# A change to a kernel

A Trainium2 kernel in Tile. Each change is traced through the code before it is run; then its result is given, and at the end why.

## The inputs

From the reference program:

~~~python
D_MODEL = 1024
BATCH = 1
SEQ = 512
DEPTH = 1
D_MIX = 2 * D_MODEL
SSD_WIDTH = D_MIX // 2
SSD_HEAD_DIM = 64
SSD_HEADS = SSD_WIDTH // SSD_HEAD_DIM
SSD_GROUPS = 2
SSD_HPG = SSD_HEADS // SSD_GROUPS
SSD_STATE = 128
SSD_CONV = 5
SSD_CHUNK = 64
XBC_WIDTH = SSD_WIDTH + 2 * SSD_GROUPS * SSD_STATE
HG_WIDTH = D_MIX - SSD_WIDTH
HG_EXPAND = 128
HG_HEADS = HG_WIDTH // HG_EXPAND
HG_DK = HG_EXPAND
HG_DV = HG_WIDTH // HG_HEADS
HG_CHUNK = 32
D_FF = 4 * D_MODEL
N_MOD = 6
EPS = 1e-6
LB_FLOOR = 1e-30
IN_SIZES = (SSD_WIDTH, XBC_WIDTH, SSD_HEADS, HG_WIDTH, HG_WIDTH, HG_WIDTH, HG_WIDTH, HG_WIDTH)
D_IN_PROJ = sum(IN_SIZES)
IN_SPLITS = tuple(np.cumsum(IN_SIZES)[:-1].tolist())
kernel_name = "hybrid_ssd_hgrn2_adaln_encoder"
_first_inputs = setup_inputs
_narrow_inputs = setup_inputs
~~~

The reference program's inputs, by name, type and shape:

~~~text
x: float32 [1, 512, 1024]
c: float32 [1, 1024]
ada_w: float32 [1, 1024, 6144]
ada_b: float32 [1, 6144]
norm_mix_w: float32 [1, 1024]
norm_mlp_w: float32 [1, 1024]
w_in: float32 [1, 1024, 7696]
conv_w: float32 [1, 5, 1536]
conv_b: float32 [1, 1536]
dt_bias: float32 [1, 2, 16]
a_log: float32 [1, 2, 16]
d_skip: float32 [1, 16]
ssd_norm_w: float32 [1, 1024]
hg_lower_bounds: float32 [2, 1, 1024]
hg_norm_w: float32 [1, 128]
w_out: float32 [1, 2048, 1024]
w_up: float32 [1, 1024, 4096]
w_down: float32 [1, 4096, 1024]
final_norm_w: float32 [1024]
~~~

## The kernel

This version passes the check below. Parts that the changes do not touch are left out, as marked.

~~~python
from contextlib import ExitStack
import numpy as np
import concourse.bass as bass
import concourse.tile as tile
from concourse import mybir
from concourse._compat import with_exitstack
F32 = mybir.dt.float32
F32R = mybir.dt.float32r
U8 = mybir.dt.uint8
AF = mybir.ActivationFunctionType
ALU = mybir.AluOpType
MULT, ADD, SUB, MIN, MAX = ALU.mult, ALU.add, ALU.subtract, ALU.min, ALU.max
PSUM = bass.MemoryType.PSUM
P = 128
T = 512
NT = 4
D = 1024
KD = 8
EPS = 1e-6
O_Z, O_X, O_B, O_DT, O_Q, O_FF, O_FB, O_I, O_G = 0, 1024, 2048, 2560, 2576, 3600, 4624, 5648, 6672
NLEV = 5
def cap(t, off, dims):
    return bass.AP(t.tensor, t.offset + off, [list(t.ap[0])] + dims)
def run_all(gen):
    for _ in gen:
        pass
class Bg:
    def __init__(self):
# ... lines 29 to 42 stand in the diff
    def drain(self):
        while self.gens:
            run_all(self.gens.pop(0))
# ... lines 46 to 53 left out
):
    nc = tc.nc
    V, A, G, PE = nc.vector, nc.scalar, nc.gpsimd, nc.tensor
    x2d = x.rearrange("o t d -> (o t) d")
    out2d = out.rearrange("o t d -> (o t) d")
    w_in2 = w_in.rearrange("o k n -> (o k) n")
    w_out2 = w_out.rearrange("o k n -> (o k) n")
    w_up2 = w_up.rearrange("o k n -> (o k) n")
    w_down2 = w_down.rearrange("o k n -> (o k) n")
# ... lines 63 to 69 stand in the diff
    ypool = ctx.enter_context(tc.tile_pool(name="ypool", bufs=1))
    actp = ctx.enter_context(tc.tile_pool(name="actp", bufs=1))
    sus = ExitStack()
    sup = sus.enter_context(tc.tile_pool(name="startup", bufs=1, side="right"))
    cnt = [0]
    def nm(s):
        cnt[0] += 1
        return f"{s}_{cnt[0]}"
    def psum(tag):
        bufs = {"mm": 3, "sc": 2, "tr": 2, "y": 1}[tag]
        return ps.tile([P, 512], F32, tag=tag, name=nm("ps_" + tag), bufs=bufs)
    def tmp():
# ... lines 82 to 92 stand in the diff
            a = a.rearrange("a b n -> (a b n)")
        elif len(a.shape) == 2:
            a = a.rearrange("a n -> (a n)")
# ... lines 96 to 120 stand in the diff
    nc.scalar.dma_start(out=crow[12:72, :], in_=conv_w.rearrange("o k (r n) -> (o k r) n", n=P))
    masks = const([P, NLEV + 1, P], "masks", U8)
    mraw = sup.tile([P, NLEV + 1, P], F32, tag="mraw", name="mraw")
    nc.scalar.dma_start(out=mraw, in_=cmask)
    G.tensor_copy(out=masks, in_=mraw)
    ones = const([P, P], "ones")
    G.memset(ones, 1.0)
    epsc = const([P, 1], "epsc")
    G.memset(epsc, EPS)
    dtb = const([P, 32], "dtb")
    alg = const([P, 32], "alg")
    dsk = const([P, 16], "dsk")
# ... lines 133 to 138 stand in the diff
    PE.transpose(out=pt[:, :P], in_=vrow, identity=ident)
# ... lines 140 to 182 stand in the diff
    su_tags = ["mm", "mm", "mm", "sc", "sc", "y"]
    su_ps = [psum(t) for t in su_tags]
    amod = const([P, 16], "amod")
    def su_h(kc):
# ... lines 187 to 194 stand in the diff
            PE.matmul(out=pa[32 * j:32 * j + 32, :256], lhsT=cz[:, k, :], rhs=av[:, k].rearrange("p a n -> p (a n)"),
                      start=k < 4, stop=k >= 4)
        sa = sup.tile([P, 256], F32, tag="sa", name=nm("sa"), bufs=2)
        V.tensor_copy(out=sa, in_=pa[:, :256])
        pm = psum("tr")
        for j in range(2):
            PE.matmul(out=pm[:, j:j + 1], lhsT=sa[:, j * P:(j + 1) * P], rhs=ones[:, 0:1], start=True, stop=True)
# ... lines 202 to 213 stand in the diff
        hi, lo = su_h(kc)
        for j in range(6):
            o, f, l = su_ps[j], kc == 0, kc == KD - 1
            wh, wl = hi[:, j * P:(j + 1) * P], lo[:, j * P:(j + 1) * P]
# ... lines 218 to 220 left out
    pt = psum("tr")
    PE.transpose(out=pt[:, :P], in_=crow, identity=ident)
    V.tensor_copy(out=cv, in_=pt[:, :P])
    def ada_acc(acc, av, k):
        sc_ = cact[:, k:k + 1]
        if k == 0:
# ... lines 227 to 232 stand in the diff
    V.tensor_tensor(out=lbe, in0=lbx, in1=lbx, op=SUB)
    A.activation(lbe, lbe, AF.Exp)
    V.reciprocal(out=lbs[:, 0, :], in_=lbe)
    V.tensor_tensor(out=lbe, in0=lbe, in1=lbs[:, 0, :], op=MULT)
    V.tensor_tensor(out=lbe, in0=lbe, in1=lbe, op=SUB)
    V.tensor_scalar(out=lbs[:, 0, :], in0=lbe, scalar1=1e-30, scalar2=None, op0=MAX)
    V.tensor_scalar(out=lbs[:, 1, :], in0=lbe, scalar1=-1.0, scalar2=1.0, op0=MULT, op1=ADD)
# ... lines 240 to 244 left out
    hg_y = ypool.tile([P, NT, D], F32, tag="hg_y", name="hg_y")
    hg_ssq = const([P, NT, 8], "hg_ssq")
    hgs = ExitStack()
    hg = hgs.enter_context(tc.tile_pool(name="hg", bufs=1))
    ssds = ExitStack()
    yps = ExitStack()
    sp = ssds.enter_context(tc.tile_pool(name="ssd", bufs=1, side="right", reuse_waits="tile"))
    xs = ypool.tile([P, NT, D], F32, tag="xs", name="xs")
    bn = sp.tile([P, 2, NT, P], F32, tag="bn", name="bn")
    ct = sp.tile([P, 2, T], F32, tag="ct", name="ct")
    cb = sp.tile([P, 2, NT, P], F32, tag="cb", name="cb")
# ... lines 256 to 260 left out
        A.copy(out=xp[:, 2:514], in_=pp)
        acc = tmp()[:, :T]
        def w(k):
            return cv[:, 12 + k * 12 + ch:13 + k * 12 + ch]
        V.tensor_scalar(out=acc, in0=xp[:, 0:T], scalar1=w(0), scalar2=cv[:, ch:ch + 1], op0=MULT, op1=ADD)
# ... lines 266 to 272 left out
        V.tensor_tensor(out=acc, in0=acc, in1=sig, op=MULT)
        pt = psum("tr")
        for tt in range(NT):
# ... lines 276 to 287 left out
        for cc in range(NT):
            s = slice(cc * P, (cc + 1) * P)
            PE.matmul(out=pc[:, s], lhsT=bt[:, s], rhs=ct[:, g, s], start=True, stop=True)
        A.copy(out=cb[:, g, :, :], in_=pc.rearrange("p (c n) -> p c n", n=P))
        prod = tmp()[:, :T]
        V.tensor_tensor(out=prod, in0=bt, in1=ct[:, g, :], op=MULT)
        pd = psum("tr")
        for cc in range(NT):
            PE.matmul(out=pd[:, cc:cc + 1], lhsT=prod[:, cc * P:(cc + 1) * P], rhs=ones[:, 0:1], start=True, stop=True)
        V.tensor_copy(out=cbd[:, g, :], in_=pd[:, :NT])
    def split(raw, nk, ncols, lo_eng=None):
        n = nk * ncols
        hi = wp.tile([P, 1088], F32R, tag="hi", name=nm("hi"))[:, :n].rearrange("p (k n) -> p k n", n=ncols)
        lo = wp.tile([P, 1088], F32R, tag="lo", name=nm("lo"))[:, :n].rearrange("p (k n) -> p k n", n=ncols)
        A.copy(out=hi, in_=raw)
        (lo_eng or V).tensor_tensor(out=lo, in0=raw, in1=hi.bitcast(F32), op=SUB)
        return hi, lo
    def unit_load(src, cols, k0=0):
# ... lines 306 to 312 stand in the diff
                r = (k0 + hf * 4) * P
                nc.sync.dma_start(out=v[:, :, o:o + n], in_=src[r:r + 4 * P, c0_:c0_ + n].rearrange("(k p) n -> p k n", p=P))
                o += n
            halves.append(v)
# ... lines 317 to 320 left out
    def mm_T(w, j, rh, rl, nk=8, pst=None, n0=0, n=T):
        o = pst if pst is not None else psum("mm")
        for k in range(nk):
            hi, lo = w[k // 4]
            wh, wl = hi[:, k % 4, j * P:(j + 1) * P], lo[:, k % 4, j * P:(j + 1) * P]
            PE.matmul(out=o[:, n0:n0 + n], lhsT=wh, rhs=rh[:, k, n0:n0 + n], start=k == 0, stop=False)
            PE.matmul(out=o[:, n0:n0 + n], lhsT=wh, rhs=rl[:, k, n0:n0 + n], start=False, stop=False)
            PE.matmul(out=o[:, n0:n0 + n], lhsT=wl, rhs=rh[:, k, n0:n0 + n], start=False, stop=k == nk - 1)
        return o
    def mm_N(w, tt, lh, ll, o, ncols, nk=8):
# ... lines 331 to 339 left out
    bgh, bgs = Bg(), Bg()
    dtr = sp.tile([P, NT, 16], F32, tag="dtr", name="dtr")
    def small(name):
        return sp.tile([P, 2, NT, 16], F32, tag=name, name=name)
    epre, wst, dec, off = small("epre"), small("wst"), small("dec"), small("off")
    coef = sp.tile([P, NT, 16], F32, tag="coef", name="coef")
    cdr = dram.tile([2, NT, 16, P], F32, tag="cdr", name="cdr")
    dts = {}
    def ssd_decays():
# ... lines 349 to 353 left out
        A.activation(sb, sb, AF.Exp, scale=-1.0)
        A.activation(alg, alg, AF.Exp)
        V.tensor_scalar(out=dt, in0=sb, scalar1=1.0, scalar2=None, op0=ADD)
        V.tensor_scalar(out=sc_, in0=dt, scalar1=-1.0, scalar2=None, op0=ADD)
        V.tensor_tensor(out=sb, in0=sb, in1=sc_, op=SUB)
        V.reciprocal(out=sc_, in_=dt)
        V.tensor_tensor(out=sb, in0=sb, in1=sc_, op=MULT)
# ... lines 361 to 367 stand in the diff
        A.activation(sb, dt, AF.Ln)
        pc = psum("tr")
        af = sa[:, 0].rearrange("p c h -> p (c h)")
# ... lines 371 to 373 left out
        PE.matmul(out=pc[:, 256:384], lhsT=ones, rhs=sa.rearrange("p d c h -> p (d c h)"), start=True, stop=True)
        fl = lambda t: t.rearrange("p d c h -> p (d c h)")
        V.tensor_copy(out=fl(sc_), in_=pc[:, 0:128])
# ... lines 377 to 379 left out
        V.tensor_tensor(out=wst, in0=wst, in1=dt, op=MULT)
        V.tensor_tensor(out=off, in0=sc_, in1=sb, op=SUB)
        pt = psum("tr")
        PE.transpose(out=pt[:, :P], in_=fl(sc_), identity=ident)
# ... lines 384 to 396 stand in the diff
            prev = None
            for cc in order:
                nxt = cc + 1 if d == 0 else cc - 1
                s = sp.tile([P, 512], F32, tag=f"st{d}{nxt}", name=nm("st"))
# ... lines 401 to 406 left out
                if prev is None:
                    A.copy(out=s, in_=pp)
                else:
                    V.tensor_tensor(out=s.rearrange("p (h q) -> p h q", q=64), in0=prev.rearrange("p (h q) -> p h q", q=64),
                                    in1=dec[:, d, cc, hs].unsqueeze(2).broadcast_to([P, 8, 64]), op=MULT)
# ... lines 412 to 460 stand in the diff
        if "K2" not in hs_:
            hs_["K2"] = hg.tile([P, 2, T], F32, tag=f"K2{hd % 2}", name=nm("K2"))
            hs_["T"] = hg.tile([P, 2, T], F32, tag=f"T0{hd % 2}", name=nm("T0"))
        K2, T0 = hs_["K2"], hs_["T"]
        A.activation(K2[:, d, :], pf, AF.Sigmoid, scale=-1.0)
        sg = tmp()[:, :T]
# ... lines 467 to 471 left out
    def hg_head(hd, hs_, vt_):
        q, K2, T0 = hs_["q"], hs_["K2"], hs_["T"]
        Q2 = hg.tile([P, 2, T], F32, tag="Q2", name=nm("Q2"))
        V.scalar_tensor_tensor(out=Q2[:, 1, :], in0=q, scalar=oml(0, hd), in1=T0[:, 1, :], op0=MULT, op1=MULT)
        V.scalar_tensor_tensor(out=Q2[:, 0, :], in0=q, scalar=oml(1, hd), in1=T0[:, 0, :], op0=MULT, op1=MULT)
        kd = tmp()[:, :T]
        V.tensor_scalar(out=kd, in0=K2[:, 0, :], scalar1=oml(0, hd), scalar2=None, op0=MULT)
        V.scalar_tensor_tensor(out=kd, in0=K2[:, 1, :], scalar=oml(1, hd), in1=kd, op0=MULT, op1=ADD)
        at = hg.tile([P, NT, P], F32, tag="at", name=nm("at"))
        pd = psum("sc")
        for cc in range(NT):
# ... lines 483 to 489 stand in the diff
            nb = P // (2 * m)
            n = T // m
            pl = psum("sc")
            if lv < 6:
# ... lines 494 to 519 left out
            tn = hg.tile([P, 3, n // 2], F32, tag=f"T{lv + 1}", name=nm("T"))
            ns = 3 if lv > 0 else 2
            V.tensor_tensor(out=tn[:, :ns, :], in0=cap(tcur, 0, [[n, ns], [2, n // 2]]), in1=cap(tcur, 1, [[n, ns], [2, n // 2]]), op=MULT)
# ... lines 523 to 529 stand in the diff
            for j in range(3):
# ... lines 531 to 537 stand in the diff
            pt = psum("tr")
            for j in range(3):
                cc = j if half == 0 else 1 + j
                PE.matmul(out=pt[:, j * P:(j + 1) * P], lhsT=kt[:, 3 * half + j, :], rhs=vh[:, cc, :], start=True, stop=True)
            A.copy(out=S[:, 3 * half:3 * half + 3, :], in_=pt[:, :384].rearrange("p (c n) -> p c n", n=P))
        for cc in (1, 2):
            V.scalar_tensor_tensor(out=S[:, cc, :], in0=S[:, cc - 1, :], scalar=tcur[:, 1, cc:cc + 1], in1=S[:, cc, :], op0=MULT, op1=ADD)
# ... lines 545 to 551 stand in the diff
            ops = [(at[:, cc, :], vh[:, cc, :])]
            if cc > 0:
                ops.append((Q2[:, 1, s], S[:, cc - 1, :]))
# ... lines 555 to 558 left out
        scr = tmp()
        for cc in range(NT):
            A.activation(scr[:, cc * P:(cc + 1) * P], py[:, cc * P:(cc + 1) * P], AF.Square, accum_out=hg_ssq[:, cc, hd:hd + 1])
# ... lines 562 to 568 stand in the diff
        V.tensor_tensor(out=hg_y[:, 2 * pair:2 * pair + 2, pr * 256:(pr + 1) * 256], in0=pg.rearrange("p (c n) -> p c n", n=256),
                        in1=sg.rearrange("p (c n) -> p c n", n=256), op=MULT)
    def hg_norm(h0, n):
        r = const([P, NT, 8], "hg_r")
        rr = r[:, :, h0:h0 + n]
        A.activation(rr, hg_ssq[:, :, h0:h0 + n], AF.Sqrt, scale=1.0 / P, bias=epsc)
        V.reciprocal(out=rr, in_=rr)
# ... lines 576 to 592 stand in the diff
            vpair[arg] = v
            if arg == 0:
# ... lines 595 to 600 left out
            else:
                for pair in range(2):
                    o = psum("mm")
# ... lines 604 to 609 stand in the diff
                for i in range(2):
                    mm_N(w, 2 * pair + i, hh, hl, o[:, i * 256:(i + 1) * 256], 256)
                (z_evac if kind == "z" else g_evac)(arg, pair, o)
                mid()
        elif kind == "x":
# ... lines 615 to 617 left out
            if arg == 1:
                ssdg[0] = ssd_group(0); bgs.add(ssdg[0])
            if arg == 3:
# ... lines 621 to 628 stand in the diff
                    hs_["q"] = hg_q_evac(hd, o)
                    hs_["gen"] = hg_head(hd, hs_, vpair[hd // 2])
                    bgh.add(hs_["gen"])
# ... lines 632 to 634 left out
    def hparts(kind, pr):
        a, b = 2 * pr, 2 * pr + 1
        return {"h0": (("ff", a), ("fb", a)), "h1": (("q", a), ("ff", b)), "h2": (("fb", b), ("q", b))}[kind]
# ... lines 638 to 648 stand in the diff
        if k in ("h0", "h1", "h2"):
            return [(cols[w_] + hd * P, P) for w_, hd in hparts(k, a)]
# ... lines 651 to 654 left out
    def split_half(u, hf):
        halves, ncols = u
        return split(halves[hf], 4, ncols)
    loaded = unit_load(w_in2, ucols(seq[0]))
    w = [split_half(loaded, 0), split_half(loaded, 1)]
    for i, u in enumerate(seq):
        nw = []
# ... lines 662 to 742 stand in the diff
    def gated_add(pso, t0, nt, cs, gt):
        ncol = cs.stop - cs.start
        tg = tmp()[:, :nt * ncol].rearrange("p (c n) -> p c n", n=ncol)
        V.tensor_tensor(out=tg, in0=pso.rearrange("p (c n) -> p c n", n=ncol),
                        in1=gt[:, cs].unsqueeze(1).broadcast_to([P, nt, ncol]), op=MULT)
        xv = x1[:, t0:t0 + nt, cs]
        V.tensor_tensor(out=xv, in0=xv, in1=tg, op=ADD)
# ... lines 750 to 755 left out
        PE.matmul(out=o, lhsT=wh, rhs=rh, start=f, stop=False)
        PE.matmul(out=o, lhsT=wh, rhs=rl, start=False, stop=False)
        PE.matmul(out=o, lhsT=wl, rhs=rh, start=False, stop=l)
    accs = [psum(t) for t in ("mm", "mm", "mm", "y")]
    for i in range(0, 16, 2):
        hi, lo = split(load_w(w_out2, korder[i], 2, 0, 512), 2, 512)
        for kk in range(2):
# ... lines 763 to 769 stand in the diff
    for i in range(0, 16, 4):
        hi, lo = split(load_w(w_out2, korder[i], 4, 512, 256), 4, 256)
        for kk in range(4):
            k = korder[i + kk]
# ... lines 774 to 780 stand in the diff
    wl_ = []
    for i in range(0, 16, 4):
        raw = load_w(w_out2, korder[i], 4, 768, 256)
        hi = wo.tile([P, 4, 256], F32R, tag="hi", name=nm("wohi"))
        lo = wo.tile([P, 4, 256], F32R, tag="lo", name=nm("wolo"))
        A.copy(out=hi, in_=raw)
        V.tensor_tensor(out=lo, in0=raw, in1=hi.bitcast(F32), op=SUB)
        wl_.append((hi, lo))
    xn2 = ypool.tile([P, NT, D], F32, tag="xs", name="xn2")
# ... lines 790 to 793 left out
        V.tensor_tensor(out=rs2[:, tt:tt + 1], in0=ssq2[:, 0, tt:tt + 1], in1=ssq2[:, 1, tt:tt + 1], op=ADD)
# ... lines 795 to 797 left out
    g_hi, g_lo = m_hi[0], m_lo[0]
    for tt in range(NT):
        row_head(tt, 768)
    for tt in range(NT):
# ... lines 802 to 809 left out
        for q in range(2):
            pt = psum("tr")
# ... lines 812 to 821 left out
            A.copy(out=gh, in_=hv)
            V.tensor_tensor(out=g_lo[:, 4 * q:4 * q + 4, tt * P:(tt + 1) * P], in0=hv, in1=gh.bitcast(F32), op=SUB)
    wos.close()
# ... lines 825 to 831 stand in the diff
    def mload(u):
        if u[0] == "up":
# ... lines 834 to 839 stand in the diff
        nw = []
# ... lines 841 to 872 stand in the diff
                for tt in range(NT):
                    o = psum("mm")
# ... lines 875 to 879 left out
                break
            for pair in range(2):
                o = psum("mm")
# ... lines 883 to 892 stand in the diff
def _constants():
    i = np.arange(P)
    p_, t_ = i[:, None], i[None, :]
    cmat = np.stack([p_ == t_, p_ <= t_, p_ >= t_, p_ > t_, p_ < t_], axis=1).astype(np.float32)
    xr = p_ ^ t_
    lv = [(xr >= (1 << l)) & (xr < (2 << l)) for l in range(NLEV)] + [p_ > t_]
    return {"cmat": cmat, "cmask": np.stack(lv, axis=1).astype(np.float32)}
def kernel(**inputs):
# ... lines 901 to 904 left out
    data = {name: np.ascontiguousarray(inputs[name]) for name in _INS}
    data.update(_constants())
    for name, a in data.items():
        arrays[f"in_{name}_dram"] = a
        args.append(nc.dram_tensor(f"in_{name}_dram", a.shape, mybir.dt.from_np(a.dtype), kind="ExternalInput").ap())
    for i, (shape, dtype) in enumerate(_OUTS):
        args.append(nc.dram_tensor(f"out_{i}_dram", shape, mybir.dt.from_np(np.dtype(dtype)), kind="ExternalOutput").ap())
# ... lines 912 to 915 left out
~~~

## The check

Each version is built for the chip and then run in the instruction-level simulator with its race detector on. The run must end, and the outputs must be finite and agree with the reference within bounds. A version can fail by a data race, a semaphore race, a deadlock, NaN or inf, wrong values, a read of memory that it has not written, or a refusal by the build. The simulator fills memory that was never written with NaN and refuses most reads of bytes that still belong to an earlier tile. Tile gives a tile its slot at its first write; tiles of one tag take their slots in the order in which the code first writes them, while other ready work may be reordered; a deadlock over slots is found when the kernel is built. The race detector takes semaphore waits and drains, with what follows from them, as order. Queue order serves between TensorE's matmuls and transposes, except in the row-tile case below; on another engine it does not order a compute instruction's write after an earlier compute instruction's read, whatever the distance. It also counts as data races, when nothing orders them, two engines on one PSUM bank and 32-partition quadrant, reads included; two matmuls from different row tiles of one tiling mode into one bank and quadrant; and two Pool instructions in which different Q7 cores both read or both write the same 16 partitions, the cores being counted from each operand's start partition. A wait on an engine's compute instruction covers its earlier compute instructions. Most reads of SBUF or PSUM bytes last written under another tensor's name are refused, padding included.

## Change 1, to the kernel above

~~~diff
--- before.py
+++ after.py
@@ -29,14 +29,13 @@
         self.gens = []
     def add(self, gen):
         self.gens.append(gen)
-    def step(self, n=1):
-        for _ in range(n):
-            while self.gens:
-                try:
-                    next(self.gens[0])
-                    break
-                except StopIteration:
-                    self.gens.pop(0)
+    def spend(self, us):
+        while us > 0 and self.gens:
+            try:
+                us -= next(self.gens[0])
+            except StopIteration:
+                self.gens.pop(0)
+        return us
     def finish(self, gen):
         while gen in self.gens:
             run_all(self.gens.pop(0))
@@ -63,7 +62,7 @@
     ada2 = ada_w.rearrange("o k n -> (o k) n")
     ada_b2 = ada_b.rearrange("o n -> (o n)")
     consts = ctx.enter_context(tc.tile_pool(name="consts", bufs=1))
-    wp = ctx.enter_context(tc.tile_pool(name="wp", bufs=3))
+    wp = ctx.enter_context(tc.tile_pool(name="wp", bufs=4))
     tp = ctx.enter_context(tc.tile_pool(name="tp", bufs=5))
     ps = ctx.enter_context(tc.tile_pool(name="ps", bufs=1, space=PSUM))
     dram = ctx.enter_context(tc.tile_pool(name="dram", bufs=1, space=bass.MemoryType.DRAM))
@@ -82,11 +81,19 @@
         return tp.tile([P, 520], F32, tag="t", name=nm("t"))
     def const(shape, name, dt=F32):
         return consts.tile(shape, dt, tag=name, name=name)
+    crow8 = sup.tile([8, P], F32, tag="crow8", name="crow8")
+    nc.sync.dma_start(out=crow8, in_=c.rearrange("o (r n) -> (o r) n", n=P))
+    cm = const([P, 5, P], "cm")
+    nc.sync.dma_start(out=cm[:, 0, :], in_=cmat[:, 0, :])
+    ident, LE, GE, GT, LT = (cm[:, i, :] for i in range(5))
+    xn = sup.tile([P, NT, D], F32, tag="xn", name="xn")
+    for tt in range(NT):
+        nc.sync.dma_start(out=xn[:, tt, :], in_=x2d[tt * P:(tt + 1) * P, :])
     vrow = sup.tile([P, P], F32, tag="vrow", name="vrow")
     G.memset(vrow, 0.0)
     r0 = 0
     rows = {}
-    for name, ap, n in (("c", c, 8), ("ada_b", ada_b2, 48), ("nmix", norm_mix_w, 8), ("nmlp", norm_mlp_w, 8),
+    for name, ap, n in (("ada_b", ada_b2, 48), ("nmix", norm_mix_w, 8), ("nmlp", norm_mlp_w, 8),
                         ("ssdn", ssd_norm_w, 8), ("hgn", hg_norm_w, 1), ("lb", hg_lower_bounds, 16)):
         a = ap
         if len(a.shape) == 3:
@@ -96,25 +103,18 @@
         nc.scalar.dma_start(out=vrow[r0:r0 + n, :], in_=a.rearrange("(r n) -> r n", n=P))
         rows[name] = r0
         r0 += n
-    cm = const([P, 5, P], "cm")
-    nc.sync.dma_start(out=cm[:, 0, :], in_=cmat[:, 0, :])
-    xn = sup.tile([P, NT, D], F32, tag="xn", name="xn")
-    for tt in range(NT):
-        nc.sync.dma_start(out=xn[:, tt, :], in_=x2d[tt * P:(tt + 1) * P, :])
-    su_cols = [O_B, O_B + 128, O_B + 256, O_B + 384, O_X, O_X + 128]
     def su_load(kc):
         av = sup.tile([P, 8, 2, P], F32, tag="ada_in", name=nm("ada_in"), bufs=3)
         for which in range(2):
             nc.sync.dma_start(
                 out=av[:, :, which, :],
                 in_=ada2[:, which * D + kc * P: which * D + (kc + 1) * P].rearrange("(k p) n -> p k n", p=P))
-        raw = wp.tile([P, 1088], F32, tag="raw", name=nm("raw"))
+        raw = wp.tile([P, 1088], F32, tag="raw", name=nm("raw"), bufs=3)
         nc.sync.dma_start(out=raw[:, 0:512], in_=w_in2[kc * P:(kc + 1) * P, O_B:O_B + 512])
         nc.sync.dma_start(out=raw[:, 512:768], in_=w_in2[kc * P:(kc + 1) * P, O_X:O_X + 256])
         return av, raw
     su_in = {k: su_load(k) for k in range(2)}
     nc.scalar.dma_start(out=cm[:, 1:, :], in_=cmat[:, 1:, :])
-    ident, LE, GE, GT, LT = (cm[:, i, :] for i in range(5))
     crow = sup.tile([P, P], F32, tag="crow", name="crow")
     G.memset(crow, 0.0)
     nc.scalar.dma_start(out=crow[0:12, :], in_=conv_b.rearrange("o (r n) -> (o r) n", n=P))
@@ -133,6 +133,45 @@
     nc.scalar.dma_start(out=dtb, in_=dt_bias.rearrange("o a h -> o (a h)").broadcast_to([P, 32]))
     nc.scalar.dma_start(out=alg, in_=a_log.rearrange("o a h -> o (a h)").broadcast_to([P, 32]))
     nc.scalar.dma_start(out=dsk, in_=d_skip.broadcast_to([P, 16]))
+    cact = const([P, 8], "cact")
+    cz = sup.tile([P, 8, 32], F32, tag="cz", name="cz")
+    G.memset(cz, 0.0)
+    pt = psum("tr")
+    PE.transpose(out=pt[:, :8], in_=crow8, identity=ident[:8, :8])
+    A.activation(cact, pt[:, :8], AF.Sigmoid)
+    V.tensor_tensor(out=cact, in0=cact, in1=pt[:, :8], op=MULT)
+    V.tensor_copy(out=cz[:, :, 0:1], in_=cact.unsqueeze(2))
+    ssq = const([P, 4], "ssq")
+    rs = const([P, 4], "rs")
+    def rstd(dst, src, n):
+        A.activation(dst, src, AF.Sqrt, scale=1.0 / n, bias=epsc)
+        V.reciprocal(out=dst, in_=dst)
+    xT = sup.tile([P, KD, T], F32, tag="xT", name="xT")
+    sqv = sup.tile([P, 2, D], F32, tag="sqv", name="sqv")
+    for tt in range(NT):
+        for q in range(2):
+            pt = psum("tr")
+            for j in range(4):
+                kc = 4 * q + j
+                PE.transpose(out=pt[:, j * P:(j + 1) * P], in_=xn[:, tt, kc * P:(kc + 1) * P], identity=ident)
+            dst = xT[:, 4 * q:4 * q + 4, tt * P:(tt + 1) * P]
+            if q == 0:
+                A.copy(out=dst, in_=pt.rearrange("p (j n) -> p j n", n=P))
+            else:
+                V.tensor_copy(out=dst, in_=pt.rearrange("p (j n) -> p j n", n=P))
+        xv, sq = xn[:, tt, :], ssq[:, tt:tt + 1]
+        if tt % 2 == 0:
+            A.activation(sqv[:, 0, :], xv, AF.Square, accum_out=sq)
+        else:
+            V.scalar_tensor_tensor(out=sqv[:, 1, :], in0=xv, scalar=1.0, in1=xv, op0=MULT, op1=MULT, accum_out=sq)
+    rstd(rs, ssq, D)
+    rd = sup.tile([P, NT, P], F32, tag="rd", name="rd")
+    for tt in range(NT):
+        V.tensor_scalar(out=rd[:, tt, :], in0=ident, scalar1=rs[:, tt:tt + 1], scalar2=None, op0=MULT)
+    pt = psum("tr")
+    PE.matmul(out=pt, lhsT=ones, rhs=rd.rearrange("p c n -> p (c n)"), start=True, stop=True)
+    rb = sup.tile([P, T], F32, tag="rb", name="rb")
+    A.copy(out=rb, in_=pt)
     vt = const([P, P], "vt")
     cv = const([P, P], "cv")
     pt = psum("tr")
@@ -140,43 +179,10 @@
     V.tensor_copy(out=vt, in_=pt[:, :P])
     def vcol(name, j):
         return vt[:, rows[name] + j:rows[name] + j + 1]
-    cact = const([P, 8], "cact")
-    c0 = vt[:, rows["c"]:rows["c"] + 8]
-    A.activation(cact, c0, AF.Sigmoid)
-    V.tensor_tensor(out=cact, in0=cact, in1=c0, op=MULT)
-    cz = sup.tile([P, 8, 32], F32, tag="cz", name="cz")
-    V.memset(cz, 0.0)
-    V.tensor_copy(out=cz[:, :, 0:1], in_=cact.unsqueeze(2))
-    ssq = const([P, 4], "ssq")
-    rs = const([P, 4], "rs")
-    def rstd(dst, src, n):
-        A.activation(dst, src, AF.Sqrt, scale=1.0 / n, bias=epsc)
-        V.reciprocal(out=dst, in_=dst)
-    sqv = sup.tile([P, 2, D], F32, tag="sqv", name="sqv")
-    for tt in range(NT):
-        xv, sq = xn[:, tt, :], ssq[:, tt:tt + 1]
-        if tt % 2 == 0:
-            A.activation(sqv[:, 0, :], xv, AF.Square, accum_out=sq)
-        else:
-            V.scalar_tensor_tensor(out=sqv[:, 1, :], in0=xv, scalar=1.0, in1=xv, op0=MULT, op1=MULT, accum_out=sq)
-    for q in range(2):
-        sl = slice(2 * q, 2 * q + 2)
-        rstd(rs[:, sl], ssq[:, sl], D)
-    for tt in range(NT):
-        if tt % 2 == 0:
-            A.activation(xn[:, tt, :], xn[:, tt, :], AF.Copy, scale=rs[:, tt:tt + 1])
-        else:
-            V.tensor_scalar(out=xn[:, tt, :], in0=xn[:, tt, :], scalar1=rs[:, tt:tt + 1], scalar2=None, op0=MULT)
-    xT = sup.tile([P, KD, T], F32, tag="xT", name="xT")
-    def x_transpose(kc):
-        pt = psum("tr")
-        for tt in range(NT):
-            PE.transpose(out=pt[:, tt * P:(tt + 1) * P], in_=xn[:, tt, kc * P:(kc + 1) * P], identity=ident)
-        A.copy(out=xT[:, kc, :], in_=pt)
     h_hi = actp.tile([P, KD, T], F32R, tag="A_hi", name="h_hi")
     h_lo = actp.tile([P, KD, T], F32R, tag="A_lo", name="h_lo")
     def load_w(src, k0, nk, col0, ncols):
-        raw = wp.tile([P, 1088], F32, tag="raw", name=nm("raw"))
+        raw = wp.tile([P, 1088], F32, tag="raw", name=nm("raw"), bufs=3)
         v = raw[:, :nk * ncols].rearrange("p (k n) -> p k n", n=ncols)
         nc.sync.dma_start(out=v, in_=src[k0 * P:(k0 + nk) * P, col0:col0 + ncols].rearrange("(k p) n -> p k n", p=P))
         return v
@@ -187,8 +193,6 @@
         av, raw = su_in.pop(kc)
         hi = wp.tile([P, 1088], F32R, tag="hi", name=nm("hi"))
         lo = wp.tile([P, 1088], F32R, tag="lo", name=nm("lo"))
-        A.copy(out=hi[:, :768], in_=raw[:, :768])
-        V.tensor_tensor(out=lo[:, :768], in0=raw[:, :768], in1=hi[:, :768].bitcast(F32), op=SUB)
         pa = psum("tr")
         for k in range(8):
             j = k % 4
@@ -202,12 +206,13 @@
         V.tensor_tensor(out=amod[:, 8 + kc:9 + kc], in0=pm[:, 0:1], in1=vcol("ada_b", kc), op=ADD)
         V.scalar_tensor_tensor(out=amod[:, kc:kc + 1], in0=pm[:, 1:2], scalar=1.0, in1=vcol("ada_b", 8 + kc), op0=ADD, op1=ADD)
         V.tensor_tensor(out=amod[:, kc:kc + 1], in0=amod[:, kc:kc + 1], in1=vcol("nmix", kc), op=MULT)
-        V.tensor_scalar(out=xT[:, kc, :], in0=xT[:, kc, :], scalar1=amod[:, kc:kc + 1], scalar2=amod[:, 8 + kc:9 + kc], op0=MULT, op1=ADD)
-        A.copy(out=h_hi[:, kc, :], in_=xT[:, kc, :])
-        V.tensor_tensor(out=h_lo[:, kc, :], in0=xT[:, kc, :], in1=h_hi[:, kc, :].bitcast(F32), op=SUB)
+        xk, sh = xT[:, kc, :], amod[:, 8 + kc:9 + kc]
+        V.scalar_tensor_tensor(out=xk, in0=xk, scalar=amod[:, kc:kc + 1], in1=rb, op0=MULT, op1=MULT)
+        A.activation(h_hi[:, kc, :], xk, AF.Identity, bias=sh)
+        V.scalar_tensor_tensor(out=h_lo[:, kc, :], in0=xk, scalar=sh, in1=h_hi[:, kc, :].bitcast(F32), op0=ADD, op1=SUB)
+        A.copy(out=hi[:, :768], in_=raw[:, :768])
+        V.tensor_tensor(out=lo[:, :768], in0=raw[:, :768], in1=hi[:, :768].bitcast(F32), op=SUB)
         return hi, lo
-    for kc in range(KD):
-        x_transpose(kc)
     for kc in range(KD):
         if kc + 2 < KD:
             su_in[kc + 2] = su_load(kc + 2)
@@ -227,6 +232,30 @@
             V.tensor_scalar(out=acc, in0=av, scalar1=sc_, scalar2=None, op0=MULT)
         else:
             V.scalar_tensor_tensor(out=acc, in0=av, scalar=sc_, in1=acc, op0=MULT, op1=ADD)
+    def ada_T(which, dst):
+        for q in range(2):
+            acc = tmp()[:, :512]
+            for k in range(8):
+                av = tmp()[:, :512]
+                nc.scalar.dma_start(out=av, in_=ada2[k * P:(k + 1) * P, which * D + q * 512:which * D + (q + 1) * 512])
+                ada_acc(acc, av, k)
+                if k < 7:
+                    yield 0.7
+            pm = psum("tr")
+            for j in range(4):
+                PE.matmul(out=pm[:, j:j + 1], lhsT=acc[:, j * P:(j + 1) * P], rhs=ones[:, 0:1], start=True, stop=True)
+            b0 = rows["ada_b"] + which * 8 + 4 * q
+            V.tensor_tensor(out=dst[:, 4 * q:4 * q + 4], in0=pm[:, :4], in1=vt[:, b0:b0 + 4], op=ADD)
+            yield 0.8
+    g1T, b2, a2, g2T = (const([P, 8], n) for n in ("g1T", "b2", "a2", "g2T"))
+    def ada_rest():
+        yield from ada_T(2, g1T)
+        yield from ada_T(3, b2)
+        yield from ada_T(4, a2)
+        V.tensor_scalar(out=a2, in0=a2, scalar1=1.0, scalar2=None, op0=ADD)
+        V.tensor_tensor(out=a2, in0=a2, in1=vt[:, rows["nmlp"]:rows["nmlp"] + 8], op=MULT)
+    bga = Bg()
+    bga.add(ada_rest())
     lbx = vt[:, rows["lb"]:rows["lb"] + 16]
     lbs = const([P, 3, 16], "lbs")
     lbe = const([P, 16], "lbe")
@@ -306,7 +335,7 @@
         ncols = sum(n for _, n in cols)
         halves = []
         for hf in range(2):
-            raw = wp.tile([P, 1088], F32, tag="raw", name=nm("raw"))
+            raw = wp.tile([P, 1088], F32, tag="raw", name=nm("raw"), bufs=3)
             v = raw[:, :4 * ncols].rearrange("p (k n) -> p k n", n=ncols)
             o = 0
             for c0_, n in cols:
@@ -361,7 +390,7 @@
         A.activation(dt, dt, AF.Ln)
         V.tensor_tensor(out=dt, in0=dt, in1=sb, op=ADD)
         V.scalar_tensor_tensor(out=dt, in0=sa, scalar=0.0, in1=dt, op0=MAX, op1=ADD)
-        yield
+        yield 2.0
         for d in range(2):
             V.scalar_tensor_tensor(out=sa[:, d], in0=dt[:, d], scalar=-1.0,
                                    in1=alg[:, d * 16:(d + 1) * 16].unsqueeze(1).broadcast_to([P, NT, 16]), op0=MULT, op1=MULT)
@@ -384,13 +413,13 @@
         ctt = tmp()
         V.tensor_copy(out=ctt[:, :P], in_=pt[:, :P])
         nc.scalar.dma_start(out=cdr.rearrange("d c h t -> (d c h) t"), in_=ctt[:, :P])
-        yield
+        yield 2.0
     def ssd_group(g):
         hs = slice(g * 8, (g + 1) * 8)
         dt = dts["dt"]
         V.tensor_tensor(out=coef[:, :, hs], in0=dt[:, 1, :, hs], in1=cbd[:, g, :].unsqueeze(2).broadcast_to([P, NT, 8]), op=MULT)
         V.tensor_tensor(out=coef[:, :, hs], in0=coef[:, :, hs], in1=dsk[:, hs].unsqueeze(1).broadcast_to([P, NT, 8]), op=ADD)
-        yield
+        yield 0.3
         st = {}
         for d in range(2):
             order = [0, 1, 2] if d == 0 else [3, 2, 1]
@@ -412,49 +441,49 @@
                     V.tensor_tensor(out=s, in0=s, in1=pp, op=ADD)
                 st[d, nxt] = s
                 prev = s
-                yield
-        for cp in range(2):
-            e = sp.tile([P, 2, 8, P], F32, tag="e", name=nm("e"))
-            for ci in range(2):
-                cc = 2 * cp + ci
-                bc = sp.tile([P, 8, P], F32, tag="bc", name=nm("bc"))
-                for d, dst in ((0, e[:, ci]), (1, bc)):
-                    src = cdr[d, cc, hs, :].rearrange("h t -> (h t)")
-                    nc.scalar.dma_start(out=dst.rearrange("p h t -> p (h t)"), in_=src.partition_broadcast(P))
-                    V.tensor_tensor(out=dst, in0=dst, in1=off[:, d, cc, hs].unsqueeze(2).broadcast_to([P, 8, P]), op=SUB)
-                V.copy_predicated(out=e[:, ci], mask=masks[:, NLEV, :].unsqueeze(1).broadcast_to([P, 8, P]), data=bc)
-                yield
+                yield 0.7 if cc == order[0] else 1.9
+        for cc in range(NT):
+            e = sp.tile([P, 8, P], F32, tag="e", name=nm("e"))
+            bc = sp.tile([P, 8, P], F32, tag="bc", name=nm("bc"))
+            for d, dst in ((0, e), (1, bc)):
+                src = cdr[d, cc, hs, :].rearrange("h t -> (h t)")
+                nc.scalar.dma_start(out=dst.rearrange("p h t -> p (h t)"), in_=src.partition_broadcast(P))
+                V.tensor_tensor(out=dst, in0=dst, in1=off[:, d, cc, hs].unsqueeze(2).broadcast_to([P, 8, P]), op=SUB)
+            V.copy_predicated(out=e, mask=masks[:, NLEV, :].unsqueeze(1).broadcast_to([P, 8, P]), data=bc)
             A.activation(e, e, AF.Exp)
-            for ci in range(2):
-                cc = 2 * cp + ci
-                ev = e[:, ci]
-                V.tensor_tensor(out=ev, in0=ev, in1=cb[:, g, cc, :].unsqueeze(1).broadcast_to([P, 8, P]), op=MULT)
-                py = psum("y")
-                for h in range(8):
-                    PE.matmul(out=py[:, h * 64:(h + 1) * 64], lhsT=ev[:, h, :],
-                              rhs=xs[:, cc, g * 512 + h * 64:g * 512 + (h + 1) * 64], start=True, stop=True)
-                yv = xs[:, cc, g * 512:(g + 1) * 512]
-                y3 = yv.rearrange("p (h q) -> p h q", q=64)
-                V.tensor_tensor(out=y3, in0=y3, in1=coef[:, cc, hs].unsqueeze(2).broadcast_to([P, 8, 64]), op=MULT)
-                V.tensor_tensor(out=yv, in0=yv, in1=py, op=ADD)
-                for d in range(2):
-                    if (d, cc) not in st:
-                        continue
-                    pi = psum("sc")
-                    PE.matmul(out=pi, lhsT=ct[:, g, cc * P:(cc + 1) * P], rhs=st[d, cc], start=True, stop=True)
-                    ti = tmp()[:, :512]
-                    V.tensor_tensor(out=ti.rearrange("p (h q) -> p h q", q=64), in0=pi.rearrange("p (h q) -> p h q", q=64),
-                                    in1=epre[:, d, cc, hs].unsqueeze(2).broadcast_to([P, 8, 64]), op=MULT)
-                    V.tensor_tensor(out=yv, in0=yv, in1=ti, op=ADD)
-                yield
+            yield 3.4
+            V.tensor_tensor(out=e, in0=e, in1=cb[:, g, cc, :].unsqueeze(1).broadcast_to([P, 8, P]), op=MULT)
+            py = psum("y")
+            for h in range(8):
+                PE.matmul(out=py[:, h * 64:(h + 1) * 64], lhsT=e[:, h, :],
+                          rhs=xs[:, cc, g * 512 + h * 64:g * 512 + (h + 1) * 64], start=True, stop=True)
+            yv = xs[:, cc, g * 512:(g + 1) * 512]
+            y3 = yv.rearrange("p (h q) -> p h q", q=64)
+            V.tensor_tensor(out=y3, in0=y3, in1=coef[:, cc, hs].unsqueeze(2).broadcast_to([P, 8, 64]), op=MULT)
+            V.tensor_tensor(out=yv, in0=yv, in1=py, op=ADD)
+            yield 2.3
+            for d in range(2):
+                if (d, cc) not in st:
+                    continue
+                pi = psum("sc")
+                PE.matmul(out=pi, lhsT=ct[:, g, cc * P:(cc + 1) * P], rhs=st[d, cc], start=True, stop=True)
+                ti = tmp()[:, :512]
+                V.tensor_tensor(out=ti.rearrange("p (h q) -> p h q", q=64), in0=pi.rearrange("p (h q) -> p h q", q=64),
+                                in1=epre[:, d, cc, hs].unsqueeze(2).broadcast_to([P, 8, 64]), op=MULT)
+                V.tensor_tensor(out=yv, in0=yv, in1=ti, op=ADD)
+                yield 1.2
+    zssq = const([P, 4, NT], "zssq")
     def z_evac(j, pair, pz):
         sg = tmp()[:, :512]
         A.activation(sg, pz, AF.Sigmoid)
         V.tensor_tensor(out=sg, in0=pz, in1=sg, op=MULT)
         yv = xs[:, 2 * pair:2 * pair + 2, j * 256:(j + 1) * 256]
         V.tensor_tensor(out=yv, in0=yv, in1=sg.rearrange("p (c n) -> p c n", n=256), op=MULT)
+        for i in range(2):
+            tt = 2 * pair + i
+            A.activation(sg[:, i * 256:(i + 1) * 256], yv[:, i, :], AF.Square, accum_out=zssq[:, j, tt:tt + 1])
     def hg_q_evac(hd, pq):
-        q = hg.tile([P, T], F32, tag=f"q{hd % 2}", name=nm("q"))
+        q = hg.tile([P, T], F32, tag="q", name=nm("q"))
         A.copy(out=q, in_=pq)
         return q
     def hg_f_evac(hd, d, pf, hs_):
@@ -483,7 +512,7 @@
             s = slice(cc * P, (cc + 1) * P)
             PE.matmul(out=pd[:, s], lhsT=kd[:, s], rhs=q[:, s], start=True, stop=True)
         A.copy(out=at.rearrange("p c n -> p (c n)"), in_=pd)
-        yield
+        yield 2.6
         tcur = T0
         for lv in range(7):
             m = 1 << lv
@@ -523,7 +552,7 @@
             if lv == 0:
                 A.copy(out=tn[:, 2, :], in_=tn[:, 0, :])
             tcur = tn
-            yield
+            yield 2.1 if lv < NLEV else 1.5
         kt = hg.tile([P, 6, P], F32, tag="kt", name=nm("kt"))
         for half in range(2):
             pt = psum("tr")
@@ -531,7 +560,7 @@
                 cc = j if half == 0 else 1 + j
                 PE.transpose(out=pt[:, j * P:(j + 1) * P], in_=K2[:, half, cc * P:(cc + 1) * P], identity=ident)
             A.copy(out=kt[:, 3 * half:3 * half + 3, :], in_=pt[:, :384].rearrange("p (c n) -> p c n", n=P))
-        yield
+        yield 0.1
         vh = vt_[:, :, (hd % 2) * P:(hd % 2 + 1) * P]
         S = hg.tile([P, 6, P], F32, tag="S", name=nm("S"))
         for half in range(2):
@@ -545,7 +574,7 @@
         for cc in (2, 1):
             j = 3 + cc - 1
             V.scalar_tensor_tensor(out=S[:, j, :], in0=S[:, j + 1, :], scalar=tcur[:, 0, cc:cc + 1], in1=S[:, j, :], op0=MULT, op1=ADD)
-        yield
+        yield 1.1
         py = psum("y")
         for cc in range(NT):
             s = slice(cc * P, (cc + 1) * P)
@@ -562,7 +591,7 @@
         yv = hg_y[:, :, hd * P:(hd + 1) * P]
         if hs_.get("g_first"):
             V.tensor_tensor(out=yv, in0=yv, in1=py.rearrange("p (c n) -> p c n", n=P), op=MULT)
-        yield
+        yield 0.7
     def g_evac(pr, pair, pg):
         sg = tmp()[:, :512]
         A.activation(sg, pg, AF.Sigmoid)
@@ -576,17 +605,37 @@
         for cc in range(NT):
             yv = hg_y[:, cc, h0 * P:(h0 + n) * P].rearrange("p (h v) -> p h v", v=P)
             V.tensor_tensor(out=yv, in0=yv, in1=rr[:, cc, :].unsqueeze(2).broadcast_to([P, n, P]), op=MULT)
+    m_hi, m_lo = [None, None], [None, None]
+    def mix_T(grp, j):
+        src = xs if grp == 0 else hg_y
+        wcol = vcol("ssdn", j) if grp == 0 else vcol("hgn", 0)
+        pt = psum("tr")
+        for tt in range(NT):
+            PE.transpose(out=pt[:, tt * P:(tt + 1) * P], in_=src[:, tt, j * P:(j + 1) * P], identity=ident)
+        hi, lo = m_hi[grp][:, j, :], m_lo[grp][:, j, :]
+        A.activation(hi, pt, AF.Copy, scale=wcol)
+        V.scalar_tensor_tensor(out=lo, in0=pt, scalar=wcol, in1=hi.bitcast(F32), op0=MULT, op1=SUB)
+    def mix_early():
+        hg_norm(0, 6)
+        yield 3.5
+        for j in range(6):
+            mix_T(1, j)
+            yield 0.7
     for j, ch in enumerate((8, 9, 10, 11, 0, 1)):
         conv_tile(ch, su_ps[j])
     for g in range(2):
         scores_ssd(g)
     vpair = {}
+    z_phase = [False]
     ssdg = {}
     heads = {}
-    rate = {"h": 2, "s": 1}
-    def mid():
-        bgh.step(rate["h"])
-        bgs.step(rate["s"])
+    def mid(us=4.0):
+        left = bgh.spend(0.6 * us)
+        left = bgs.spend(0.4 * us + max(left, 0))
+        if left > 0:
+            left = bgh.spend(left)
+        if z_phase[0] and left > 0:
+            bga.spend(left)
     def do_unit(kind, arg, w):
         if kind == "i":
             v = hg.tile([P, NT, 256], F32, tag="V", name=nm("V"), bufs=2)
@@ -604,6 +653,7 @@
                     for i in range(2):
                         mm_N(w, 2 * pair + i, hh, hl, o[:, i * 256:(i + 1) * 256], 256)
                     A.copy(out=v[:, 2 * pair:2 * pair + 2, :], in_=o.rearrange("p (c n) -> p c n", n=256))
+                    mid()
         elif kind in ("z", "g"):
             for pair in range(2):
                 o = psum("mm")
@@ -621,8 +671,10 @@
                 ssdg[1] = ssd_group(1); bgs.add(ssdg[1])
         else:
             for j, (what, hd) in enumerate(hparts(kind, arg)):
-                if hd >= 2 and what == "ff":
+                if what == "ff" and hd >= 2:
                     bgh.finish(heads[hd - 2]["gen"])
+                if what == "q" and hd >= 1:
+                    bgh.finish(heads[hd - 1]["gen"])
                 hs_ = heads.setdefault(hd, {"g_first": True})
                 o = mm_T(w, j, h_hi, h_lo)
                 if what == "q":
@@ -638,11 +690,12 @@
     cols = {"z": O_Z, "x": O_X, "q": O_Q, "ff": O_FF, "fb": O_FB, "i": O_I, "g": O_G}
     seq = [("i", 0), ("x", 1), ("x", 2), ("x", 3)]
     for pr in range(4):
-        seq += [("h0", pr), ("g", pr), ("h1", pr), ("h2", pr)]
-        if pr < 3:
-            seq.append(("i", pr + 1))
+        fill = [("i", pr + 1)] if pr < 3 else []
         if pr == 1:
-            seq += [("z", 0), ("z", 1)]
+            fill += [("z", 0)]
+        if pr == 2:
+            fill += [("z", 1)]
+        seq += [("g", pr), ("h0", pr), ("h1", pr)] + fill + [("h2", pr)]
     seq += [("z", 2), ("z", 3)]
     def ucols(u):
         k, a = u
@@ -662,81 +715,50 @@
         if i + 1 < len(seq):
             nxt = unit_load(w_in2, ucols(seq[i + 1]))
             nw.append(split_half(nxt, 0))
+            nw.append(split_half(nxt, 1))
         if u == ("z", 0):
             bgs.finish(ssdg[0])
         if u == ("z", 2):
+            z_phase[0] = True
             bgs.drain()
             ssds.close()
             ypl = yps.enter_context(tc.tile_pool(name="ypl", bufs=1, side="right", reuse_waits="tile"))
+            m_hi[1] = ypl.tile([P, KD, T], F32R, tag="B_hi", name="m_hi1")
+            m_lo[1] = ypl.tile([P, KD, T], F32R, tag="B_lo", name="m_lo1")
+            bgh.finish(heads[5]["gen"])
+            bgs.add(mix_early())
         do_unit(u[0], u[1], w)
-        if nw:
-            nw.append(split_half(nxt, 1))
         w = nw
-        bgh.step(rate["h"])
-        bgs.step(rate["s"])
+        mid()
     bgh.drain()
-    for tt in range(NT):
-        scr = wp.tile([P, 1088], F32, tag="raw", name=nm("scr"))
-        A.activation(scr[:, :D], xs[:, tt, :], AF.Square, accum_out=ssq[:, tt:tt + 1])
+    hg_norm(6, 2)
+    for j in range(6, 8):
+        mix_T(1, j)
+    V.tensor_tensor(out=zssq[:, 0:2, :], in0=zssq[:, 0:2, :], in1=zssq[:, 2:4, :], op=ADD)
+    V.tensor_tensor(out=ssq, in0=zssq[:, 0, :], in1=zssq[:, 1, :], op=ADD)
     rstd(rs, ssq, D)
     for tt in range(NT):
-        A.activation(xs[:, tt, :], xs[:, tt, :], AF.Copy, scale=rs[:, tt:tt + 1])
-    hg_norm(0, 8)
-    m_hi = [actp.tile([P, KD, T], F32R, tag="A_hi", name="m_hi0"), ypl.tile([P, KD, T], F32R, tag="B_hi", name="m_hi1")]
-    m_lo = [actp.tile([P, KD, T], F32R, tag="A_lo", name="m_lo0"), ypl.tile([P, KD, T], F32R, tag="B_lo", name="m_lo1")]
-    def mix_T(grp, j):
-        src = xs if grp == 0 else hg_y
-        wcol = vcol("ssdn", j) if grp == 0 else vcol("hgn", 0)
-        pt = psum("tr")
-        for tt in range(NT):
-            PE.transpose(out=pt[:, tt * P:(tt + 1) * P], in_=src[:, tt, j * P:(j + 1) * P], identity=ident)
-        hi, lo = m_hi[grp][:, j, :], m_lo[grp][:, j, :]
-        A.activation(hi, pt, AF.Copy, scale=wcol)
-        V.scalar_tensor_tensor(out=lo, in0=pt, scalar=wcol, in1=hi.bitcast(F32), op0=MULT, op1=SUB)
-    for grp in (1, 0):
-        for j in range(KD):
-            mix_T(grp, j)
+        if tt % 2:
+            A.activation(xs[:, tt, :], xs[:, tt, :], AF.Copy, scale=rs[:, tt:tt + 1])
+        else:
+            V.tensor_scalar(out=xs[:, tt, :], in0=xs[:, tt, :], scalar1=rs[:, tt:tt + 1], scalar2=None, op0=MULT)
+    m_hi[0] = actp.tile([P, KD, T], F32R, tag="A_hi", name="m_hi0")
+    m_lo[0] = actp.tile([P, KD, T], F32R, tag="A_lo", name="m_lo0")
+    for j in range(KD):
+        mix_T(0, j)
     hgs.close()
     mp = ctx.enter_context(tc.tile_pool(name="mlp", bufs=1, reuse_waits="tile"))
     wos = ExitStack()
     wo = wos.enter_context(tc.tile_pool(name="wo", bufs=4, reuse_waits="tile"))
-    def ada_part(which):
-        acc = mp.tile([P, D], F32, tag="acc", name=nm("acc"))
-        for k in range(8):
-            av = mp.tile([P, D], F32, tag="araw", name=nm("araw"), bufs=2)
-            nc.scalar.dma_start(out=av, in_=ada2[k * P:(k + 1) * P, which * D:(which + 1) * D])
-            ada_acc(acc, av, k)
-            yield acc
-    def ada_bcast(which, dst):
-        b_ = mp.tile([P, D], F32, tag="adab", name=nm("adab"))
-        nc.scalar.dma_start(out=b_, in_=ada_b[:, which * D:(which + 1) * D].broadcast_to([P, D]))
-        for acc in ada_part(which):
-            yield
-        for j in range(2):
+    gate = mp.tile([P, D], F32, tag="gate", name="gate1")
+    def spread(src, dst):
+        for q in range(2):
+            dg = tmp()[:, :512]
+            for j in range(4):
+                V.tensor_scalar(out=dg[:, j * P:(j + 1) * P], in0=ident, scalar1=src[:, 4 * q + j:4 * q + j + 1], scalar2=None, op0=MULT)
             pm = psum("tr")
-            PE.matmul(out=pm, lhsT=ones, rhs=acc[:, j * 512:(j + 1) * 512], start=True, stop=True)
-            V.tensor_tensor(out=dst[:, j * 512:(j + 1) * 512], in0=pm, in1=b_[:, j * 512:(j + 1) * 512], op=ADD)
-        yield
-    def ada_T(which, dst):
-        for acc in ada_part(which):
-            yield
-        pm = psum("tr")
-        for j in range(8):
-            PE.matmul(out=pm[:, j:j + 1], lhsT=acc[:, j * P:(j + 1) * P], rhs=ones[:, 0:1], start=True, stop=True)
-        b0 = rows["ada_b"] + which * 8
-        V.tensor_tensor(out=dst, in0=pm[:, :8], in1=vt[:, b0:b0 + 8], op=ADD)
-        yield
-    gate = mp.tile([P, D], F32, tag="gate", name="gate1")
-    b2 = const([P, 8], "b2")
-    a2 = const([P, 8], "a2")
-    def ada_mid():
-        yield from ada_bcast(2, gate)
-        yield from ada_T(3, b2)
-        yield from ada_T(4, a2)
-        V.tensor_scalar(out=a2, in0=a2, scalar1=1.0, scalar2=None, op0=ADD)
-        V.tensor_tensor(out=a2, in0=a2, in1=vt[:, rows["nmlp"]:rows["nmlp"] + 8], op=MULT)
-    bga = Bg()
-    bga.add(ada_mid())
+            PE.matmul(out=pm, lhsT=ones, rhs=dg, start=True, stop=True)
+            A.copy(out=dst[:, q * 512:(q + 1) * 512], in_=pm)
     x1 = ypool.tile([P, NT, D], F32, tag="hg_y", name="x1")
     for tt in range(NT):
         nc.scalar.dma_start(out=x1[:, tt, :], in_=x2d[tt * P:(tt + 1) * P, :])
@@ -763,7 +785,8 @@
             k = korder[i + kk]
             for tt in range(NT):
                 mm3(accs[tt], mh(k, tt), ml(k, tt), hi[:, kk, :], lo[:, kk, :], i + kk == 0, i + kk == 15)
-        bga.step(2)
+        bga.spend(2.0)
+    spread(g1T, gate)
     for tt in range(NT):
         gated_add(accs[tt], tt, 1, slice(0, 512), gate)
     accs = [psum(t) for t in ("sc", "sc", "mm", "mm")]
@@ -774,7 +797,7 @@
             for tt in range(NT):
                 mm3(accs[tt][:, :256], mh(k, tt), ml(k, tt), hi[:, kk, :], lo[:, kk, :],
                     i + kk == 0, i + kk == 15)
-        bga.step(3)
+        bga.spend(4.0)
     for tt in range(NT):
         gated_add(accs[tt][:, :256], tt, 1, slice(512, 768), gate)
     bga.drain()
@@ -825,7 +848,7 @@
     yps.close()
     up_ = ctx.enter_context(tc.tile_pool(name="upool", bufs=1, side="right", reuse_waits="tile"))
     gate2 = mp.tile([P, D], F32, tag="gate", name="gate2")
-    bga.add(ada_bcast(5, gate2))
+    bga.add(ada_T(5, g2T))
     units = []
     for fb_ in range(4):
         units += [("up", fb_, j) for j in range(4)] + [("dn", fb_, j) for j in range(4)]
@@ -834,6 +857,26 @@
             return unit_load(w_up2, [(u[1] * 1024 + u[2] * 256, 256)])
         return unit_load(w_down2, [(u[2] * 256, 256)], k0=u[1] * 8)
     us = {}
+    def relu2(u, j, o):
+        r = tmp()[:, :T]
+        A.activation(r, o, AF.Relu)
+        uh = up_.tile([P, T], F32R, tag="uh", name=nm("uh"), bufs=14)
+        ul = up_.tile([P, T], F32R, tag="ul", name=nm("ul"), bufs=14)
+        A.activation(uh, r, AF.Square)
+        V.tensor_tensor(out=r, in0=r, in1=r, op=MULT)
+        V.tensor_tensor(out=ul, in0=r, in1=uh.bitcast(F32), op=SUB)
+        us[u[1], u[2] * 2 + j] = (uh, ul)
+    first = []
+    for u in units[:2]:
+        ld = mload(u)
+        first.append([split_half(ld, 0), split_half(ld, 1)])
+    os_ = [psum(t) for t in ("mm", "mm", "mm", "y")]
+    for n0 in (0, 256):
+        for q in range(4):
+            mm_T(first[q // 2], q % 2, g_hi, g_lo, pst=os_[q], n0=n0, n=256)
+    for q in range(4):
+        relu2(units[q // 2], q % 2, os_[q])
+    units = units[2:]
     loaded = mload(units[0])
     w = [split_half(loaded, 0), split_half(loaded, 1)]
     for i, u in enumerate(units):
@@ -841,32 +884,20 @@
         if i + 1 < len(units):
             nxt = mload(units[i + 1])
             nw.append(split_half(nxt, 0))
+            nw.append(split_half(nxt, 1))
         if u[0] == "up":
-            os_ = None
-            if i == 0:
-                os_ = [psum("mm"), psum("mm")]
-                for n0 in (0, 256):
-                    for j in range(2):
-                        mm_T(w, j, g_hi, g_lo, pst=os_[j], n0=n0, n=256)
             for j in range(2):
-                o = os_[j] if os_ else mm_T(w, j, g_hi, g_lo)
-                r = tmp()[:, :T]
-                A.activation(r, o, AF.Relu)
-                uh = up_.tile([P, T], F32R, tag="uh", name=nm("uh"), bufs=14)
-                ul = up_.tile([P, T], F32R, tag="ul", name=nm("ul"), bufs=14)
-                A.activation(uh, r, AF.Square)
-                V.tensor_tensor(out=r, in0=r, in1=r, op=MULT)
-                V.tensor_tensor(out=ul, in0=r, in1=uh.bitcast(F32), op=SUB)
-                us[u[1], u[2] * 2 + j] = (uh, ul)
+                relu2(u, j, mm_T(w, j, g_hi, g_lo))
         else:
             if u == ("dn", 0, 0):
                 bga.drain()
+                spread(g2T, gate2)
             def lh(k, tt, fb_=u[1]):
                 return us[fb_, k][0][:, tt * P:(tt + 1) * P]
             def ll(k, tt, fb_=u[1]):
                 return us[fb_, k][1][:, tt * P:(tt + 1) * P]
             if u == units[-1]:
-                fnw = mp.tile([P, D], F32, tag="adab", name="fnw")
+                fnw = mp.tile([P, D], F32, tag="fnw", name="fnw")
                 nc.scalar.dma_start(out=fnw, in_=final_norm_w.partition_broadcast(P))
                 for tt in range(NT):
                     row_head(tt, 768)
@@ -883,10 +914,8 @@
                 for i2 in range(2):
                     mm_N(w, 2 * pair + i2, lh, ll, o[:, i2 * 256:(i2 + 1) * 256], 256)
                 gated_add(o, 2 * pair, 2, slice(u[2] * 256, u[2] * 256 + 256), gate2)
-        if nw:
-            nw.append(split_half(nxt, 1))
         w = nw
-        bga.step(2)
+        bga.spend(4.0)
 _INS = ["x", "c", "ada_w", "ada_b", "norm_mix_w", "norm_mlp_w", "w_in", "conv_w", "conv_b", "dt_bias", "a_log",
         "d_skip", "ssd_norm_w", "hg_lower_bounds", "hg_norm_w", "w_out", "w_up", "w_down", "final_norm_w"]
 _OUTS = [((1, 512, 1024), "float32")]
~~~

### Trace

1. Diff, in order:
   - `Bg.step` becomes `Bg.spend(us)`, driven by yielded costs.
   - `wp` goes to bufs 4 (tags hi, lo), with `raw` pinned to 3.
   - `crow8` is loaded separately; `c` leaves `vrow`; `cm` and `xn` loads move up.
   - `cact`, `cz` (now `G.memset`), raw-x transposes, `rd`, `rb` replace the normalise-then-transpose code.
   - `su_h` folds in `rb`.
   - `ada_T` uses `tmp()`; `g1T, b2, a2, g2T` are constants.
   - Yields get costs; `e` halves to one chunk; `zssq` is added; `q` becomes one tag.
   - `mix_T` is moved, `mix_early` is new and `mid` is rewritten; `seq` is reordered; both next halves are split before the unit.
   - The tail uses `hg_norm(6, 2)`, `zssq` sums and `spread`.
   - The MLP start runs two `up` units together through `relu2`; `fnw` gets its own tag.

2. Startup. `PE.transpose(out=pt[:, :8], in_=crow8, identity=ident[:8, :8])`: input [8,128], output [128,8], and only those 8 columns are read. `ident` needs `cm[:, 0, :]`, whose DMA is printed above it. `ones` and `epsc` are written by Pool before this block. `cz` is zeroed by Pool, then `V.tensor_copy` writes column 0; Tile orders that dependency. `vrow` now holds 48+8+8+8+1+16 = 89 rows, and `vcol` uses `rows`; the printed readers of `rows["c"]` are gone.

3. Does dropping the scale of `xn` lose it? Each `pt` gets four transposes and is copied whole to `xT[:, 4q:4q+4, tt*P..]`. `rd[:, tt, :]` is the identity scaled by `rs[:, tt]`; `ones` times it gives rs of token n in every partition, 512 columns, one bank. Then xk = xT·amod·rb, `h_hi` = xk + sh, and `h_lo` = (xk + sh) − h_hi. That equals the earlier value. Each V instruction has at most one PSUM tensor input. The scale survives.

4. `hi`/`lo` slots. In the loop, `w` holds two and both `nw` halves are split before `do_unit`: four slots. At the MLP start `first` holds 2 units × 2 halves = 4. The next `mload` split comes after all matmuls on `first` in code order, so its slot wait is on work already emitted. `raw` has 3 slots, each released by its split.

5. Slots of `t` (5). `ada_T` keeps `acc` across yields. First writes: the `av` DMA at k=0, then `acc`. Could later `av` tiles block on `acc`? Slots come from a free pool, so `acc` holds one and four circulate; each `av` is freed by its `ada_acc`, which waits only on that DMA and on `acc`. `z_evac`, `gated_add`, `spread` and `relu2` take one temporary at a time and release it in their own segment. No cycle.

6. `q` is now single. `if what == "q" and hd >= 1: bgh.finish(heads[hd - 1]["gen"])` precedes the evacuation, so every reader of the previous `q` is emitted first. `K2` and `T0` alternate by hd % 2, and `ff` finishes head hd−2. First trip: g0, h0 (ff0, fb0), h1 (q0, ff1), i1, h2 (fb1, q1). In the middle: i2 sits after h1 of pair 1, where q2 finished head 1; the slot of V pair 0 is free by code order. `heads[hd-1]["gen"]` exists each time. `("g", pr)` writes `hg_y` before the head multiplies it.

7. `ssd_group` now has `e` [P,8,P] per chunk. DMA, subtraction, `copy_predicated`, Exp, times `cb`, then matmul reads. `xs` is modified after `py`, and the states were taken from `xs` in earlier segments. `z` 0 waits on `bgs.finish(ssdg[0])`; z2 on `bgs.drain()`. Columns of z0 and z1 are 0 to 511, group 0 only.

8. Nothing drains `bgs` after `mix_early` is added. Does it always complete before `m_hi[1]` is read? Remaining `mid` calls: two pairs and one tail call for each of z2 and z3, six in all. Each gives `bgs` at least 0.4·4.0 = 1.6. Call 1: the norm, 1.6−3.5 < 0. Call 2: 1.6→0.9→0.2→−0.5, so j = 0, 1, 2. Call 3: j = 3, 4, 5. All six are emitted with three calls spare. Heads 0 to 5 are finished by `bgh.finish(heads[5]["gen"])`. `hg_norm(6, 2)` and j = 6, 7 follow `bgh.drain()`.

9. `hg_norm` now runs twice and allocates `hg_r` twice under one name and tag, bufs 1. The first tile's readers are all emitted in `mix_early`'s first step, and the second writes 6:8 and reads only that. Whether the builder minds the repeated name is not printed.

10. Is `g1T` complete at `spread(g1T, gate)`? `ada_T` has 2 × 8 = 16 yields, the last after the write of columns 4 to 7. The first out loop has 8 trips of `spend(2.0)`, three steps each (0.7·3 = 2.1), 24 steps even with no help from `mid`. It is complete. `b2` and `a2` precede use by `bga.drain()`; `g2T` by the drain at `("dn", 0, 0)`. `spread` builds a diagonal and sums it over partitions, giving the row in every partition.

11. `zssq[:, j, tt]`: j in 0..3, tt in 0..3, every cell written by `z_evac` once. (0+2)+(1+3) gives the sum over 1024 columns. `sg` is overwritten as scratch after V reads it; Tile tracks that reuse.

12. MLP start: `psum` takes mm×3 and y×1. Each `mm_T` closes its 256-column group before the other half of the bank starts, so a `first_mm` clears only bits of a finished group. On the Trainium skill's PSUM page such a clear leaves data intact.

13. Space at startup. Right pool: 24576+3072+16384+16384+8192+1024+2048+512+512+512+2048+2048 = 77312. `wp` 11·4352 = 47872; `tp` 10400; `ypool` and `actp` 65536; constants about 6 KiB. About 207,000 bytes, against the roughly 208 KiB (212,992) usable by the Trainium skill's SBUF page. In the hg plus ssd phase the change is 8704 − 4096 − 2048, about +2.5 KiB plus small constants. Its total cannot be formed, since tiles in left-out lines count, but the printed ones alone bring it near the limit. After `hgs.close()` the `mlp` pool loses 12 KiB.

14. Weighing: every traced value is written before it is read, and slot waits point backwards in code order. The riskiest new access is the read of `m_hi[1]` columns 0 to 5, closed by the guaranteed `bgs.spend(0.4 * us + max(left, 0))` over six `mid` calls. The remaining doubts are SBUF space in the hg/ssd phase and the repeated name, neither shown as a fault. The forecast is a pass.

Verdict before the run: it passes the check (chance of passing: 77 in 100).

### Result

The version passed the check.

## Why change 1 passed

A near version read memory that it had not written, or went out of bounds:

~~~text
RuntimeError: Attempt to read data for sbuf tensor hg_y_604 (id: 77) accessed memory that's partially uninitialized
~~~

From that version to this one:

~~~diff
--- before.py
+++ after.py
@@ -691,9 +691,10 @@
     seq = [("i", 0), ("x", 1), ("x", 2), ("x", 3)]
     for pr in range(4):
-        seq += [("h0", pr), ("h1", pr), ("g", pr), ("h2", pr)]
-        if pr < 3:
-            seq.append(("i", pr + 1))
+        fill = [("i", pr + 1)] if pr < 3 else []
         if pr == 1:
-            seq += [("z", 0), ("z", 1)]
+            fill += [("z", 0)]
+        if pr == 2:
+            fill += [("z", 1)]
+        seq += [("g", pr), ("h0", pr), ("h1", pr)] + fill + [("h2", pr)]
     seq += [("z", 2), ("z", 3)]
     def ucols(u):
~~~

`hg_head` ends with `V.tensor_tensor(out=yv, in0=yv, in1=py...`, which reads all four token blocks of `hg_y` for that head. `g_evac` is the first writer, two blocks per `pair`, so both pairs must be emitted before the head's last segment. That order is fixed by the code, and Tile then tracks it.

This version lists `("g", pr)` before `h0` and `h1`; the head generator is added only when `("q", a)` in `h1` is evacuated, so both writes always come first. The older kernel also had `g` before `h1`.

The near version put `g` after `h1`. Head `a` was then queued, and `mid()` runs between the two pairs of `g`. The segments before the last cost 2.6 + 5·2.1 + 2·1.5 + 0.1 + 1.1 = 17.3. With `bgs` empty, `mid` passes its share back to `bgh`, so about four calls can reach the last segment after pair 0 only. The message, `hg_y_604` "partially uninitialized", fits that half-written state. The exact call is likely only, because the `mid` calls inside the head units are left out.

The deciding rule comes from the check: most reads of bytes never written are refused, and this `V.tensor_tensor` read is one of them.

On a chip. No chip run of this version is shown, and a pass in the simulator leaves that open.

The trace in hindsight. Step 6 decided it: "`("g", pr)` writes `hg_y` before the head multiplies it", with the unit order listed for the first trip. It did not follow how far `spend` can carry a head, which is what makes that order necessary. The result settles step 9's repeated `hg_r` name and step 13's hg/ssd space, which rested on left-out tiles: the build accepted both.

To carry over. When unit order changes in a kernel whose background generators advance by a cost budget, check that every first writer of a buffer is emitted before the generator that reads it is even queued.
